# A change to a kernel

A Trainium2 kernel in raw Bass. Each change is traced through the code before it is run; then its result is given, and at the end why.

## The inputs

From the reference program:

~~~python
D_MODEL = 1024
BATCH = 1
SEQ = 256
DEPTH = 1
CHUNK = 64
N_META = 16
Q_BLOCK = 128
ROPE_THETA = 10000.0
NORM_EPS = 1e-6
NEG_INF = -1e30
FOX_HEADS = 8
FOX_HEAD_DIM = 64
DSA_HEADS = 8
Q_RANK = 256
KV_RANK = 128
QK_NOPE_DIM = 64
QK_ROPE_DIM = 32
V_HEAD_DIM = 64
IDX_HEADS = 4
IDX_HEAD_DIM = 64
IDX_ROPE_DIM = 32
IDX_TOPK_MAX = 256
N_EXPERTS = 32
TOP_K = 4
D_EXPERT = D_MODEL
SWIGLU_ALPHA = 1.702
SWIGLU_LIMIT = 7.0
EXPERT_BLOCK = 128
FOX_WIDTH = FOX_HEADS * FOX_HEAD_DIM
DSA_WIDTH = DSA_HEADS * V_HEAD_DIM
IN_SPLITS = (FOX_WIDTH, FOX_WIDTH, FOX_WIDTH, FOX_HEADS, Q_RANK, KV_RANK, QK_ROPE_DIM, IDX_HEAD_DIM, IDX_HEADS, D_MODEL, D_MODEL)
D_IN = sum(IN_SPLITS)
kernel_name = 'hybrid_fox_dsa_moe_meta_layer'
_drawn_inputs = setup_inputs
def setup_inputs(seed: int = 0) -> dict:
    key = jax.random.key(seed)
    ks = jax.random.split(key, 24)
    f32 = jnp.float32
    L = DEPTH
    def nrm(k, shape, scale):
        return jax.random.normal(k, shape, f32) * scale
    def gain(k, shape):
        return 1.0 + 0.02 * jax.random.normal(k, shape, f32)
    return {
        'x': nrm(ks[0], (BATCH, SEQ, D_MODEL), 1.0),
        'meta_tokens': nrm(ks[1], (N_META, D_MODEL), 1.0),
        'norm_mix_g': gain(ks[2], (L, D_MODEL)),
        'w_in': nrm(ks[3], (L, D_MODEL, D_IN), D_MODEL ** -0.5),
        'b_forget': nrm(ks[4], (L, FOX_HEADS), 0.1),
        'q_norm_g': gain(ks[5], (L, Q_RANK)),
        'w_uq': nrm(ks[6], (L, Q_RANK, DSA_HEADS * (QK_NOPE_DIM + QK_ROPE_DIM)), Q_RANK ** -0.5),
        'kv_norm_g': gain(ks[7], (L, KV_RANK)),
        'w_uk': nrm(ks[8], (L, DSA_HEADS, QK_NOPE_DIM, KV_RANK), KV_RANK ** -0.5),
        'w_uv': nrm(ks[9], (L, DSA_HEADS, KV_RANK, V_HEAD_DIM), KV_RANK ** -0.5),
        'w_qidx': nrm(ks[10], (L, Q_RANK, IDX_HEADS * IDX_HEAD_DIM), Q_RANK ** -0.5),
        'kidx_ln_g': gain(ks[11], (L, IDX_HEAD_DIM)),
        'kidx_ln_b': nrm(ks[12], (L, IDX_HEAD_DIM), 0.02),
        'w_branch_a': nrm(ks[13], (L, FOX_WIDTH, D_MODEL), FOX_WIDTH ** -0.5),
        'w_branch_b': nrm(ks[14], (L, DSA_WIDTH, D_MODEL), DSA_WIDTH ** -0.5),
        'w_out': nrm(ks[15], (L, D_MODEL, D_MODEL), D_MODEL ** -0.5),
        'norm_ffn_g': gain(ks[16], (L, D_MODEL)),
        'w_router': nrm(ks[17], (L, D_MODEL, N_EXPERTS), D_MODEL ** -0.5),
        'b_router': nrm(ks[18], (L, N_EXPERTS), 0.01),
        'w_gate_up': nrm(ks[19], (L, N_EXPERTS, D_MODEL, 2 * D_EXPERT), D_MODEL ** -0.5),
        'b_gate_up': nrm(ks[20], (L, N_EXPERTS, 2 * D_EXPERT), 0.01),
        'w_down': nrm(ks[21], (L, N_EXPERTS, D_EXPERT, D_MODEL), D_EXPERT ** -0.5),
        'b_down': nrm(ks[22], (L, N_EXPERTS, D_MODEL), 0.01),
        'norm_final_g': gain(ks[23], (D_MODEL,)),
    }
def setup_inputs(seed=0):
    import zlib
    import numpy as np
    out = dict(_drawn_inputs(seed))
    spreads = {}
    factors = {'kv_norm_g': 3.241, 'b_gate_up': 8.0, 'b_down': 8.0, 'norm_final_g': 2.904}
    for name, (base, spread) in spreads.items():
        noise = np.random.default_rng([zlib.crc32(name.encode()), seed]).standard_normal(out[name].shape)
        drawn = base * np.exp(spread * noise) if base else spread * noise
        out[name] = jnp.asarray(drawn.astype(out[name].dtype))
    for name, factor in factors.items():
        out[name] = (out[name] * factor).astype(out[name].dtype)
    return out
~~~

## The kernel

This version passes the check below. Parts that the changes do not touch are left out, as marked.

~~~python
import concourse.bass as bass
from concourse import mybir
from contextlib import ExitStack
P = 128
D = 1024
SEQ = 256
META = 16
KEYS = META + SEQ
CH = D // P
HEADS = 8
HD = 64
NOPE, ROPE = 64, 32
QK = NOPE + ROPE
QRANK, KVRANK = 256, 128
IH, ID = 4, 64
TOPK_SEL = 64
EXPERTS, TOPK = 32, 4
ARENA = 31800
CAP = 64
PAIRS = EXPERTS // 2
RCOLS = EXPERTS + 2
EPS = 1e-6
NEG = -1e30
RANK0 = 1000.0
TAKEN = -3e38
C_QA, C_KA, C_VA, C_MID = 0, 512, 1024, 1536
MID = 8 + QRANK + KVRANK + ROPE + ID + IH
C_GA = C_MID + MID
C_GB = C_GA + D
D_IN = C_GB + D
M_F, M_CQ, M_CKV, M_KR, M_KI, M_IW = 0, 8, 264, 392, 424, 488
TILES = [(P, META), (P, META + P), (META, 0)]
WIDTH = [META + P, META + 2 * P]
K_ID, K_LT, K_ONE, K_FM, K_CM, K_IOTA, K_COS, K_SIN = 0, 128, 256, 384, 656, 928, 992, 1040
K_THR = 1088
KCOLS = 1092
SLOT = 2048
NSLOT = 8
ESLOT = 16
MIX_LOADS = 24
PAIR_LOADS = 24
UNROLL = 2
TURNS = PAIRS // UNROLL
USES = UNROLL * PAIR_LOADS // ESLOT
LAST_READ = [("mid", 2)] * 2 + [("ka", 1), ("ka", 3), ("qa", 1), ("qa", 3)] + [("va", 2)] * 2 \
    + [("gate", 2 * m + 1) for m in range(8)] + [("ba", 3)] * 2 + [("bb", 3)] * 2 \
    + [None] * 2 + [("out", 1, 1)] * 2
V_MIX, V_FFN, V_Q, V_KV, V_ROWS = 0, 8, 16, 18, 19
def mixer_jobs():
    jobs = ["vec"]
    jobs += [("xT", 0, 0), ("xT", 0, 1), ("xT", 1, 0), ("xT", 1, 1), ("xT", 2, 0)]
    jobs += ["bias", ("mid", 0), ("mid", 1), ("mid", 2)]
    jobs += [("ka", k) for k in range(4)]
    jobs += [("cqT", 0), ("ckvT", 0)]
    jobs += [("qa", k) for k in range(4)]
    jobs += ["ukT", ("kkT", 0), "FT"]
    jobs += [("q", t, n) for t in range(2) for n in range(2)]
    jobs += [("kc", k) for k in range(4)]
    jobs += [("va", 0)]
    jobs += [("qiT", t) for t in range(2)]
    jobs += [("dots", t, h) for t in range(2) for h in range(IH)]
    jobs += [("va", 1), ("va", 2)]
    jobs += [("qT", t, n) for t in range(2) for n in range(2)]
    jobs += [("vb", t) for t in range(3)]
    items = attention_items()
    for i in range(len(items) + 2):
        if i < len(items):
            jobs.append(("S", i))
        if i >= 2:
            jobs.append(("PT", i - 2))
        if i % 2 == 1 and i < len(items):
            jobs.append(("gate", i // 2))
    jobs += [("ba", m) for m in range(4)]
    jobs += [("bb", m) for m in range(4)]
    jobs += [("out", 0, 0), ("out", 0, 1), ("out", 1, 0), ("out", 1, 1)]
    jobs += [("hT", 0, 0), ("hT", 0, 1), ("hT", 1, 0), ("hT", 1, 1)]
    return jobs
def attention_items():
    return [(b, t, h) for b in range(2) for t in range(2) for h in range(HEADS)]
WARM_UP = 4
ROT = 6
def build(nc, x, meta, w_in, b_forget, w_uq, w_uk, w_uv, w_qidx, kln_g, kln_b, w_a, w_b, w_out,
# ... lines 83 to 85 left out
    ALU, ACT, AX = mybir.AluOpType, mybir.ActivationFunctionType, mybir.AxisListType
    JOBS = mixer_jobs()
    JOB = {name: n for n, name in enumerate(JOBS)}
    ITEMS = attention_items()
    ctx = ExitStack()
    with ctx:
        def sb(name, cols, dt=f32):
            return ctx.enter_context(nc.sbuf_tensor(name, [P, cols], dt))
        def sem(name):
            return ctx.enter_context(nc.semaphore(name))
        ring = sb("ring", NSLOT * SLOT)
        kst = sb("kst", KCOLS)
        h1 = sb("h1", 2 * D)
        vraw = sb("vraw", P)
        vT = sb("vT", V_ROWS)
        biasT = sb("biasT", 16 * EXPERTS)
# ... lines 102 to 113 left out
        arena = sb("arena", ARENA)
        at = [0]
        def take(n):
            at[0] += n
            assert at[0] <= ARENA, at[0]
            return arena[:, at[0] - n:at[0]]
# ... lines 120 to 124 left out
        mid = take(3 * MID).rearrange("p (t n) -> p t n", t=3)
# ... lines 126 to 136 left out
        obT = take(4 * SEQ).rearrange("p (c k) -> p c k", c=4)
        at[0] = tail = max(at[0], 15 * D)
        xnT = take(CH * KEYS).rearrange("p (c k) -> p c k", c=CH)
        qcat = take(HEADS * SEQ)
        kcat = take(HEADS * KEYS)
        va = take(3 * 512).rearrange("p (t n) -> p t n", t=3)
# ... lines 143 to 147 left out
        selb = take(2 * KEYS)
        wrk = take(2 * KEYS)
        ukT = take(512)
        assert at[0] - tail >= (ESLOT - NSLOT) * SLOT
        more = arena[:, tail:tail + (ESLOT - NSLOT) * SLOT]
        rel = oaT.rearrange("p c k -> p (c k)")[:, 0:3 * KEYS]
        braw = qcat[0:EXPERTS, :]
        wq = gaS.rearrange("p (c n) -> p c n", c=2)
        qtok = gbS.rearrange("p (t n) -> p t n", t=2)
        rt = xs[:, 2048:2048 + 1024]
        gaS = gaS.rearrange("p (c k) -> p c k", c=CH)
        gbS = gbS.rearrange("p (c k) -> p c k", c=CH)
        qcat = qcat.rearrange("p (h k) -> p h k", h=HEADS)
        kcat = kcat.rearrange("p (h k) -> p h k", h=HEADS)
        isc = isc.rearrange("p (t k) -> p t k", t=2)
# ... lines 163 to 167 left out
        pT = pT.rearrange("p (b t k) -> p b t k", b=4, t=3)
        logf = logf.rearrange("p (a n) -> p a n", a=4)
        at[0] = 0
        hs = take(2 * D).rearrange("p (t n) -> p t n", t=2)
        hT = take(CH * SEQ).rearrange("p (c k) -> p c k", c=CH)
        xg = take(CH * P).rearrange("p (c j) -> p c j", c=CH)
        gl = take(2 * D).rearrange("p (e n) -> p e n", e=2)
        glu = take(2 * 512).rearrange("p (e n) -> p e n", e=2)
        lin = take(2 * 512).rearrange("p (e n) -> p e n", e=2)
        sg = take(2 * 512).rearrange("p (e n) -> p e n", e=2)
        act = take(2 * 512).rearrange("p (e n) -> p e n", e=2)
        yr = take(D)
        pick = take(2 * P).rearrange("p (t j) -> p t j", t=2)
        pickg = take(2 * P).rearrange("p (t j) -> p t j", t=2)
        pickgT = take(2 * P)
        gfin = take(D)
        bdn = take(D)[0:EXPERTS, :]
        which = take(P)[0:EXPERTS, :]
        fin = gl.rearrange("p e n -> p (e n)").rearrange("p (t n) -> p t n", t=2)
        assert at[0] <= tail
        ident = kst[:, K_ID:K_ID + P]
        ltri = kst[:, K_LT:K_LT + P]
        ones = kst[:, K_ONE:K_ONE + P]
# ... lines 191 to 196 left out
        psum = ctx.enter_context(nc.psum_tensor("psum", [P, 8 * 512], f32))
        bank = [psum[:, n * 512:(n + 1) * 512] for n in range(8)]
        def banks(a, b):
            return psum[:, a * 512:b * 512]
        s_x = sem("x_loaded")
        s_vec = sem("vectors_loaded")
        s_idn = sem("identity_loaded")
        s_kst = sem("constants_loaded")
        s_bias = sem("biases_loaded")
        s_mixw = sem("small_mixer_weights_loaded")
        s_late = sem("late_vectors_loaded")
        s_wr = sem("router_loaded")
        s_gfin = sem("final_gain_loaded")
        slot_loaded = [sem(f"slot{n}_loaded") for n in range(ESLOT)]
        slot_used = [sem(f"slot{n}_used") for n in range(ESLOT)]
        last_half = [sem(f"last_chunk_of_expert{e}_loaded") for e in range(2)]
        filled = [sem(f"bank{n}_filled") for n in range(ROT)]
        emptied = [sem(f"bank{n}_emptied") for n in range(ROT)]
        s_clear = sem("pool_cleared")
        s_ss = sem("x_squares_summed")
# ... lines 217 to 277 left out
        def job_bank(name):
            return bank[JOB[name] % ROT]
        def fill_begin(pe, name):
            n = JOB[name]
            if n >= ROT:
                pe.wait_ge(emptied[n % ROT], n // ROT)
        def fill_end(last, name):
            last.then_inc(filled[JOB[name] % ROT], 1)
        def wait_filled(eng, name):
            eng.wait_ge(filled[JOB[name] % ROT], JOB[name] // ROT + 1)
        def empty_end(last, name):
            last.then_inc(emptied[JOB[name] % ROT], 1)
        def wait_emptied(eng, name):
            eng.wait_ge(emptied[JOB[name] % ROT], JOB[name] // ROT + 1)
        def gate_up_done(eng, turn, u, e):
            k = PAIR_LOADS * u + 8 * e + 7
            eng.wait_ge(slot_used[place(k)], turn * USES + (k // ESLOT + 1))
        def down_done(eng, turn, u):
            k = PAIR_LOADS * u + PAIR_LOADS - 1
            eng.wait_ge(slot_used[place(k)], turn * USES + (k // ESLOT + 1))
        def slot(n):
            return ring[:, (n % NSLOT) * SLOT:(n % NSLOT + 1) * SLOT]
        def place(k):
            return (k + NSLOT) % ESLOT
        def eslot(k):
            n = place(k)
            return ring[:, n * SLOT:(n + 1) * SLOT] if n < NSLOT else more[:, (n - NSLOT) * SLOT:(n - NSLOT + 1) * SLOT]
        w_in_v = w_in[0].rearrange("(c p) n -> p c n", p=P)
        def load(sp, n, dst, src):
            if n >= NSLOT:
                wait_filled(sp, LAST_READ[n - NSLOT])
            sp.dma_start(dst, src).then_inc(slot_loaded[n % NSLOT], 16)
        def in_cols(sp, n, col, width):
            load(sp, n, slot(n)[:, 0:CH * width].rearrange("p (c n) -> p c n", c=CH),
                 w_in_v[:, :, col:col + width])
        def in_rows(sp, n, w, row):
            load(sp, n, slot(n).rearrange("p (k n) -> p k n", k=2),
                 w[0, row:row + 2 * P, :].rearrange("(k p) n -> p k n", p=P))
        @block.sync
        def _(sp):
            sp.dma_start(h1[:, 0:D], x[0, 0:P, :]).then_inc(s_x, 16)
            sp.dma_start(h1[:, D:2 * D], x[0, P:2 * P, :]).then_inc(s_x, 16)
            sp.dma_start(xs[0:META, 2 * D:3 * D], meta).then_inc(s_x, 16)
            sp.dma_start(kst[:, 0:P], consts[:, 0:P]).then_inc(s_idn, 16)
# ... lines 322 to 357 left out
            def rest_of_turn(turn, j):
                for kk in range(ESLOT, UNROLL * PAIR_LOADS):
                    sp.wait_ge(slot_used[place(kk)], turn * USES + kk // ESLOT)
                    if kk % PAIR_LOADS == PAIR_LOADS - 2:
                        continue
                    if kk % PAIR_LOADS == PAIR_LOADS - 1:
                        kk -= 1
                    expert_load(j, kk)
            def whole_pass(turn0):
                with sp.Fori(0, TURNS - 1) as j:
                    rest_of_turn(turn0 + j, j)
                    for kk in range(ESLOT):
                        sp.wait_ge(slot_used[place(kk)], (turn0 + j) * USES + USES)
                        expert_load(j + 1, kk)
                rest_of_turn(turn0 + (TURNS - 1), TURNS - 1)
# ... lines 373 to 394 left out
                    sp.dma_start(out[0, t * P:(t + 1) * P, col], fin[:, t, col]).then_inc(s_out, 16)
            sp.wait_ge(s_out, 64)
        @block.gpsimd
        def _(pool):
            nc.gpsimd.memset(st[:], 1.0).then_inc(s_clear, 1)
            nc.gpsimd.memset(mid[:, 2, :], 0.0).then_inc(s_clear, 1)
            pool.dma_start(braw, b_gu[0]).then_inc(s_bias, 16)
            pool.dma_start(kst[:, P:KCOLS], consts[:, P:KCOLS]).then_inc(s_kst, 16)
            for dst, src in ((bfor, b_forget), (klng, kln_g), (klnb, kln_b), (brt, b_router)):
                pool.dma_start(dst[:], src.broadcast_to([P, dst.shape[1]])).then_inc(s_late, 16)
            pool.dma_start(wuk.rearrange("p (k r) -> p k r", k=4),
                           w_uk[0].rearrange("(k a) n r -> (a n) k r", a=2)).then_inc(s_mixw, 16)
            pool.dma_start(wuv.rearrange("p (h v) -> p h v", h=HEADS),
                           w_uv[0].rearrange("h r v -> r h v")).then_inc(s_mixw, 16)
            pool.dma_start(wq[:, :, 0:768], w_uq[0].rearrange("(c p) n -> p c n", p=P)).then_inc(s_mixw, 16)
            pool.dma_start(wq[:, :, 768:1024], w_qidx[0].rearrange("(c p) n -> p c n", p=P)).then_inc(s_mixw, 16)
            pool.dma_start(wr[:].rearrange("p (c e) -> p c e", c=CH),
                           w_router[0].rearrange("(c p) e -> p c e", p=P)).then_inc(s_wr, 16)
            for t in range(2):
                for n in range(2):
                    wait_filled(pool, ("xT", t, n))
            nc.gpsimd.memset(qaT[HD:HD + 1, :, :], 1.0).then_inc(s_clear, 1)
            wait_emptied(pool, "FT")
            for h in range(HEADS):
                pool.dma_start(kaT[HD:HD + 1, h, :], nF[h:h + 1, :]).then_inc(s_nf, 16)
        @block.scalar
        def _(sc):
            row = [0]
            def vec(dram, rows):
                sc.dma_start(vraw[row[0]:row[0] + rows, :],
                             dram.rearrange("a (c p) -> (a c) p", p=P)).then_inc(s_vec, 16)
                row[0] += rows
# ... lines 427 to 432 left out
            sc.wait_ge(s_x, 48)
            sc.activation(xs[:, 0:D], h1[:, 0:D], ACT.Square, accum_out=st[:, 0:1]).then_inc(s_ss, 1)
            sc.wait_ge(s_ms, 1)
            sc.activation(st[:, 3:5], st[:, 3:5], ACT.Sqrt).then_inc(s_sd, 1)
# ... lines 437 to 440 left out
            def copy_out(name, dst, src):
                wait_filled(sc, name)
                empty_end(sc.activation(dst, src, ACT.Copy), name)
            def strips_out(name, dst, width):
                wait_filled(sc, name)
                for j in range(4):
                    ins = sc.activation(dst[0:META, 2, j * width:(j + 1) * width],
                                        job_bank(name)[32 * j:32 * j + META, 0:width], ACT.Copy)
                empty_end(ins, name)
# ... lines 450 to 458 left out
            sc.wait_ge(s_ach, 2)
            sc.activation(e, e, ACT.Ln, bias=1.0).then_inc(s_fl, 1)
            for t in range(3):
                wait_emptied(sc, ("mid", t))
            for t in range(2):
                sc.activation(rel[:, 0, 0:QRANK], mid[:, t, M_CQ:M_CQ + QRANK], ACT.Square,
# ... lines 465 to 472 left out
            def two_heads_out(name, dst, k, width):
                wait_filled(sc, name)
                sc.activation(dst[0:64, 2 * k, :], job_bank(name)[0:64, 0:width], ACT.Copy)
                empty_end(sc.activation(dst[0:64, 2 * k + 1, :], job_bank(name)[64:128, 0:width], ACT.Copy), name)
# ... lines 477 to 508 left out
            def output_tile(n):
                sc.wait_ge(s_pv, 4 * n + 4)
                dst = (oaT if n < 2 else obT)[:, :, (n % 2) * P:(n % 2 + 1) * P]
                sc.activation(dst, bank[6 + n % 2].rearrange("p (c k) -> p c k", c=4), ACT.Copy).then_inc(s_on, 1)
            for i, (b, t, h) in enumerate(ITEMS):
                w = WIDTH[t]
                wait_emptied(sc, ("S", i))
                if i >= 3:
                    wait_filled(sc, ("PT", i - 3))
                sc.activation(pr[:, i % 3, 0:w], sm[:, i % 3, 0:w], ACT.Exp, scale=-1.0,
                              bias=st[:, 16 + i % 3:17 + i % 3],
                              accum_out=rk[:, i:i + 1]).then_inc(s_exp, 1)
                if i % 2 == 1:
                    name = ("gate", i // 2)
                    dst = (gaS if i < 16 else gbS)[:, i // 2 % CH, :]
                    wait_filled(sc, name)
                    empty_end(sc.activation(dst, job_bank(name)[:, 0:SEQ], ACT.Sigmoid), name)
                if i % 8 == 3 and i > 8:
                    output_tile(i // 8 - 1)
            output_tile(3)
            sc.activation(st[:, 60:61], st[:, 61:62], ACT.Sqrt)
            for t in range(2):
                for n in range(2):
                    wait_emptied(sc, ("out", t, n))
                sc.activation(gl[:, 0, 0:D], h1[:, t * D:(t + 1) * D], ACT.Square,
                              accum_out=st[:, 20 + t:21 + t]).then_inc(s_hss, 1)
                sc.wait_ge(s_hms, t + 1)
                sc.activation(st[:, 22 + t:23 + t], st[:, 22 + t:23 + t], ACT.Sqrt).then_inc(s_hsd, 1)
                sc.wait_ge(s_hri, t + 1)
                sc.activation(hs[:, t, :], h1[:, t * D:(t + 1) * D], ACT.Copy,
                              scale=st[:, 22 + t:23 + t]).then_inc(s_hs, 1)
            sc.dma_start(bdn, b_dn[0]).then_inc(s_bdn, 16)
            sc.dma_start(gfin, norm_final_g.rearrange("(a n) -> a n", a=1).broadcast_to([P, D])).then_inc(s_gfin, 16)
            for t in range(2):
                sc.wait_ge(s_rmx, t + 1)
                sc.activation(rk[:, 64 + 32 * t:96 + 32 * t], rk[:, 32 * t:32 * t + 32], ACT.Exp,
                              bias=st[:, 24 + t:25 + t]).then_inc(s_rex, 1)
            sc.wait_ge(s_np, 1)
            n_pass = sc.value_load(npi[0:1, 0:1], min_val=1, max_val=SEQ // CAP)
            with sc.Fori(0, n_pass) as b:
                with sc.Fori(0, TURNS) as j:
                    turn = sc.snap(b * TURNS + j)
                    for u in range(UNROLL):
                        g = turn * UNROLL + u
                        sc.wait_ge(s_pgf, g + 1)
                        sc.activation(pickgT, bank[0][:, 0:2 * P], ACT.Copy).then_inc(s_pgt, 1)
                        for e in range(2):
                            gate_up_done(sc, turn, u, e)
                            sc.activation(gl[:, e, :], banks(2 + 2 * e, 4 + 2 * e), ACT.Copy).then_inc(s_gl, 1)
                            sc.wait_ge(s_glu, g * 2 + (e + 1))
                            sc.activation(sg[:, e, :], glu[:, e, :], ACT.Sigmoid, scale=1.702).then_inc(s_sig, 1)
                        sc.wait_ge(s_dn0, g + 1)
                        sc.activation(yr[:, 0:512], bank[2], ACT.Copy).then_inc(s_y, 1)
                        down_done(sc, turn, u)
                        sc.activation(yr[:, 512:D], bank[3], ACT.Copy).then_inc(s_y, 1)
            sc.activation(st[:, 60:61], st[:, 61:62], ACT.Sqrt)
            for t in range(2):
# ... lines 566 to 571 left out
        def _(dve):
            v = nc.vector
            chain = [0]
            def link(ins):
                chain[0] += 1
                ins.then_inc(s_dch, 1)
                dve.wait_ge(s_dch, chain[0])
            def scaled(dst, src, vec, cols):
                return v.tensor_tensor(dst, src, vec.unsqueeze(2).broadcast_to([P] + cols), ALU.mult)
            def rope4(dst1, dst2, x1, x2, c, s, tmp):
                a, b_, c_, d_ = tmp
                v.tensor_tensor(a, x1, c, ALU.mult)
                v.tensor_tensor(b_, x2, s, ALU.mult)
                v.tensor_tensor(c_, x1, s, ALU.mult)
                link(v.tensor_tensor(d_, x2, c, ALU.mult))
                v.tensor_tensor(dst1, a, b_, ALU.subtract)
                return v.tensor_tensor(dst2, c_, d_, ALU.add)
# ... lines 589 to 592 left out
            def input_scale(n, tiles):
                a, e = tiles[0], tiles[-1] + 1
                dve.wait_ge(s_ss, n + 1)
                v.tensor_scalar(st[:, 3 + a:3 + e], st[:, a:e], 1.0 / D, EPS, ALU.mult,
                                ALU.add).then_inc(s_ms, 1)
                dve.wait_ge(s_sd, n + 1)
                link(v.reciprocal(st[:, 3 + a:3 + e], st[:, 3 + a:3 + e]))
                for t in tiles:
                    rows = TILES[t][0]
                    src = h1[:, t * D:(t + 1) * D] if t < 2 else xs[0:META, 2 * D:3 * D]
                    v.tensor_scalar(xs[0:rows, t * D:(t + 1) * D], src, st[0:rows, 3 + t:4 + t], None,
                                    ALU.mult).then_inc(s_xs, 1)
            def input_features(t):
                rows, col = TILES[t]
                for n in range(2 if t < 2 else 1):
                    name = ("xT", t, n)
                    wait_filled(dve, name)
                    cs = 4 if t < 2 else CH
                    src = job_bank(name)[:, 0:cs * rows].rearrange("p (c k) -> p c k", c=cs)
                    empty_end(scaled(xnT[:, 4 * n:4 * n + cs, col:col + rows], src,
                                     vT[:, V_MIX + 4 * n:V_MIX + 4 * n + cs], [cs, rows]), name)
            input_scale(0, (0, 1))
            wait_filled(dve, "vec")
            empty_end(v.tensor_copy(vT[:], job_bank("vec")[:, 0:V_ROWS]), "vec")
            wait_emptied(dve, "vec")
            input_features(0)
            input_scale(1, (2,))
            input_features(1)
            input_features(2)
            wait_filled(dve, "bias")
            empty_end(v.tensor_copy(biasT[:], job_bank("bias")), "bias")
            dve.wait_ge(s_late, 64)
            for t in range(3):
                wait_emptied(dve, ("mid", t))
            z = logf[:, 0, :].rearrange("p (t h) -> p t h", t=3)
            v.tensor_tensor(z, mid[:, :, M_F:M_F + HEADS], bfor[:].unsqueeze(1).broadcast_to([P, 3, HEADS]),
                            ALU.add).then_inc(s_fz, 1)
            ki = mid[:, :, M_KI:M_KI + ID]
            kc = kk[:, :, 0:ID]
            link(v.tensor_reduce(st[:, 32:35], ki, AX.X, ALU.add))
# ... lines 633 to 718 left out
                    ins = v.tensor_tensor_reduce(out=sm[:, i % 3, 0:w], in0=job_bank(("S", i))[:, 0:w],
                                                 in1=mask, scale=-scale, scalar=3e38, op0=ALU.add,
                                                 op1=ALU.min, accum_out=st[:, 16 + i % 3:17 + i % 3])
# ... lines 722 to 760 left out
            def pick_tile(t, col):
                return v.tensor_tensor(pick[:, t, :].rearrange("p (e j) -> p e j", e=2),
                                       iota.unsqueeze(1).broadcast_to([P, 2, CAP]),
                                       rk3[:, t, col].unsqueeze(2).broadcast_to([P, 2, CAP]), ALU.is_equal)
            def pick_pair(col):
                pick_tile(0, col)
                return pick_tile(1, col)
            def gate_pair(col):
                for t in range(2):
                    ins = v.tensor_tensor(pickg[:, t, :].rearrange("p (e j) -> p e j", e=2),
                                          pick[:, t, :].rearrange("p (e j) -> p e j", e=2),
                                          gt3[:, t, col].unsqueeze(2).broadcast_to([P, 2, CAP]), ALU.mult)
                return ins
            def gathered(n):
                for k in range(2):
                    dve.wait_ge(s_gath, n * 2 + (k + 1))
                    scaled(xg[:, 4 * k:4 * k + 4, :], bank[k].rearrange("p (c j) -> p c j", c=4),
                           vT[:, V_FFN + 4 * k:V_FFN + 4 * k + 4], [4, P]).then_inc(s_xg, 1)
            def add_rows(n):
                for t in range(2):
                    dve.wait_ge(s_sc, n * 2 + (t + 1))
                    half = h1[:, t * D:(t + 1) * D]
                    v.tensor_tensor(half, half, banks(4 + 2 * t, 6 + 2 * t), ALU.add).then_inc(s_acc[t], 1)
# ... lines 784 to 787 left out
            def add_projected(t, n):
                name = ("out", t, n)
                wait_filled(dve, name)
                dst = h1[:, t * D + 512 * n:t * D + 512 * (n + 1)]
                empty_end(v.tensor_tensor(dst, dst, job_bank(name), ALU.add), name)
            def features_out(t, n):
                name = ("hT", t, n)
                wait_filled(dve, name)
                src = job_bank(name).rearrange("p (c k) -> p c k", c=4)
                empty_end(scaled(hT[:, 4 * n:4 * n + 4, t * P:(t + 1) * P], src,
                                 vT[:, V_FFN + 4 * n:V_FFN + 4 * n + 4], [4, P]), name)
            def row_scale(t):
                dve.wait_ge(s_hss, t + 1)
                v.tensor_scalar(st[:, 22 + t:23 + t], st[:, 20 + t:21 + t], 1.0 / D, EPS, ALU.mult,
                                ALU.add).then_inc(s_hms, 1)
                dve.wait_ge(s_hsd, t + 1)
                v.reciprocal(st[:, 22 + t:23 + t], st[:, 22 + t:23 + t]).then_inc(s_hri, 1)
                dve.wait_ge(s_hri, t + 1)
            def choose(t):
                dve.wait_ge(s_rt, t + 1)
                link(v.scalar_tensor_tensor(lg[:, t, :], bank[7 - t][:, 0:EXPERTS], st[:, 22 + t:23 + t],
                                            brt[:], ALU.mult, ALU.add))
                m8 = top8[:, 8 * t:8 * t + 8]
                link(v.max(m8, lg[:, t, :]))
                v.tensor_scalar(st[:, 24 + t:25 + t], m8[:, 0:1], -1.0, None, ALU.mult).then_inc(s_rmx, 1)
                link(v.memset(m8[:, 4:8], 3e38))
                link(v.match_replace(wk[:, 32 * t:32 * t + 32], m8, lg[:, t, :], TAKEN))
                v.tensor_scalar(msk[:, 32 * t:32 * t + 32], wk[:, 32 * t:32 * t + 32], TAKEN / 2, None,
                                ALU.is_lt).then_inc(s_mask, 1)
                dve.wait_ge(s_mask, t + 1)
            def rank_tile(t):
                dve.wait_ge(s_rank, t + 1)
                v.scalar_tensor_tensor(rk3[:, t, 0:EXPERTS], bank[7][:, 64 + 32 * t:96 + 32 * t], RANK0,
                                       msk[:, 32 * t:32 * t + 32], ALU.add, ALU.mult).then_inc(s_rkt, 1)
                dve.wait_ge(s_rkt, t + 1)
                pick_tile(t, slice(0, 2)).then_inc(s_pick0, 1)
# ... lines 824 to 836 left out
            rank_tile(1)
            link(v.tensor_reduce(st[:, 48:49], bank[7][:, 128:160], AX.X, ALU.max))
            link(v.tensor_tensor(st[:, 52:56], thr, st[:, 48:49].broadcast_to([P, SEQ // CAP]), ALU.is_lt))
            link(v.tensor_reduce(st[:, 49:50], st[:, 52:56], AX.X, ALU.add))
# ... lines 841 to 845 left out
            link(v.reciprocal(st[:, 26:28], st[:, 26:28]))
            link(v.tensor_tensor(gt3[:, :, 0:EXPERTS], ex.rearrange("p (t e) -> p t e", t=2),
                                 st[:, 26:28].unsqueeze(2).broadcast_to([P, 2, EXPERTS]), ALU.mult))
            dve.wait_ge(s_pick0, 2)
            gate_pair(slice(0, 2)).then_inc(s_pick, 1)
            link(v.tensor_copy(gt3[:, :, EXPERTS:RCOLS], gt3[:, :, 0:2]))
            link(v.tensor_scalar(rk3[:, :, EXPERTS:RCOLS], rk3[:, :, 0:2], -float(CAP), None, ALU.add))
            dve.wait_ge(s_np, 1)
            n_pass = dve.value_load(npi[0:1, 0:1], min_val=1, max_val=SEQ // CAP)
            bias = biasT[:].rearrange("p (m e) -> p m e", e=EXPERTS)
            STEPS = 9
            with dve.Fori(0, n_pass) as b:
                with dve.Fori(0, TURNS) as j:
                    turn = dve.snap(b * TURNS + j)
                    first = dve.snap(turn * (UNROLL * STEPS) + b)
                    step = [0]
                    def mlink(ins):
                        step[0] += 1
                        ins.then_inc(s_moe, 1)
                        dve.wait_ge(s_moe, first + step[0])
                    for u in range(UNROLL):
# ... lines 867 to 869 left out
                        v.tensor_copy(which.rearrange("p (e j) -> p e j", e=2),
                                      ident[0:EXPERTS, bass.ds(pair, 2)].unsqueeze(2)
                                      .broadcast_to([EXPERTS, 2, CAP]))
                        mlink(pick_pair(bass.ds(pair + 2, 2)))
                        gate_pair(bass.ds(pair + 2, 2)).then_inc(s_pick, 1)
                        for e in range(2):
                            rows = banks(6, 8).rearrange("p (m j) -> p m j", m=8)
                            def with_bias(dst, src, m):
                                return v.tensor_tensor(
                                    dst.rearrange("p (m j) -> p m j", m=8), src,
                                    bias[:, m:m + 8, bass.ds(pair + e, 1)].broadcast_to([P, 8, CAP]), ALU.add)
# ... lines 881 to 886 left out
                            mlink(v.scalar_tensor_tensor(lin[:, e, :], lin[:, e, :], 1.0, glu[:, e, :],
                                                         ALU.add, ALU.mult))
                            v.tensor_tensor(act[:, e, :], lin[:, e, :], sg[:, e, :], ALU.mult).then_inc(s_act, 1)
                        gathered(g + 1)
                        add_rows(g)
# ... lines 892 to 908 left out
        def _(pe):
            mm = nc.tensor.matmul
            tr = nc.tensor.transpose
            def loaded(n):
                pe.wait_ge(slot_loaded[n % NSLOT], 16 * (n // NSLOT + 1))
            def used(last, n):
                last.then_inc(slot_used[place(n)], 1)
            def win(n, width=256):
                return slot(n)[:, 0:CH * width].rearrange("p (c n) -> p c n", c=CH)
            pe.wait_ge(s_clear, 2)
            for _ in range(WARM_UP):
                mm(bank[7][:, 0:MID], mid[:, 2, 0:P], mid[:, 2, :], start=True, stop=True)
            pe.wait_ge(s_idn, 16)
            pe.wait_ge(s_vec, 64)
            fill_end(tr(job_bank("vec")[:, 0:V_ROWS], vraw[0:V_ROWS, :], ident[0:V_ROWS, 0:V_ROWS]), "vec")
            for t, (rows, col) in enumerate(TILES):
                pe.wait_ge(s_xs, t + 1)
                for n in range(2 if t < 2 else 1):
                    name = ("xT", t, n)
                    fill_begin(pe, name)
                    for c in range(4 if t < 2 else CH):
                        ins = tr(job_bank(name)[:, c * rows:(c + 1) * rows],
                                 xs[0:rows, t * D + (4 * n + c) * P:t * D + (4 * n + c + 1) * P],
                                 ident[0:rows, 0:rows])
                    fill_end(ins, name)
            pe.wait_ge(s_bias, 16)
            fill_begin(pe, "bias")
            for m in range(16):
                ins = tr(job_bank("bias")[:, m * EXPERTS:(m + 1) * EXPERTS], braw[:, m * P:(m + 1) * P],
                         ident[0:EXPERTS, 0:EXPERTS])
            fill_end(ins, "bias")
            half = MID // 2
            for t, (rows, col) in enumerate(TILES[0:2]):
                for n in range(2):
                    wait_emptied(pe, ("xT", t, n))
                name = ("mid", t)
                fill_begin(pe, name)
                for s in range(2):
                    loaded(s)
                    for c in range(CH):
                        ins = mm(job_bank(name)[:, s * half:(s + 1) * half], xnT[:, c, col:col + rows],
                                 win(s, half)[:, c, :], start=c == 0, stop=c == CH - 1)
                fill_end(ins, name)
            def meta_strips(name, width, weight):
                fill_begin(pe, name)
                chunks = CH if weight(0, 1) is not None else 1
                for c in range(chunks):
                    for j in range(4):
                        lhs = xnT[:, c, 0:META] if chunks > 1 else ckvT[:, 0:META]
                        ins = mm(job_bank(name)[32 * j:32 * j + META, 0:width], lhs, weight(j, c),
                                 start=c == 0, stop=c == chunks - 1)
                fill_end(ins, name)
            q = MID // 4
            wait_emptied(pe, ("xT", 2, 0))
            meta_strips(("mid", 2), q, lambda j, c: win(j // 2, half)[:, c, (j % 2) * q:(j % 2 + 1) * q])
            def feature_major(name, s, k, cols, width):
                fill_begin(pe, name)
                loaded(s)
                for c in range(CH):
                    ins = mm(job_bank(name)[:, 0:width], win(s)[:, c, k * P:(k + 1) * P],
                             xnT[:, c, cols:cols + width], start=c == 0, stop=c == CH - 1)
                fill_end(ins, name)
# ... lines 971 to 1004 left out
            FT = job_bank("FT")
# ... lines 1006 to 1030 left out
            def fox_values(t):
                name = ("va", t)
                rows, col = TILES[t]
                fill_begin(pe, name)
                for s in range(2):
                    loaded(6 + s)
                    for c in range(CH):
                        ins = mm(job_bank(name)[:, s * 256:(s + 1) * 256], xnT[:, c, col:col + rows],
                                 win(6 + s)[:, c, :], start=c == 0, stop=c == CH - 1)
                fill_end(ins, name)
# ... lines 1041 to 1093 left out
            def transposed(i):
                b, t, h = ITEMS[i]
                name = ("PT", i)
                fill_begin(pe, name)
                pe.wait_ge(s_pn, i + 1)
                for k in range(t + 1):
                    tr(job_bank(name)[:, k * P:(k + 1) * P], pr[:, i % 3, META + k * P:META + (k + 1) * P],
                       ident)
                fill_end(tr(job_bank(name)[0:META, 256:384], pr[:, i % 3, 0:META], ident), name)
# ... lines 1103 to 1150 left out
            def project(t, n, c0, c1):
                name = ("out", t, n)
                if c0 == 0:
                    fill_begin(pe, name)
                for c in range(c0, c1):
                    if t == 0 and n == 0 and c % 2 == 0:
                        pe.wait_ge(s_mg, c // 2 + 1)
                        loaded(20 + c // 2)
                    w = slot(20 + c // 2).rearrange("p (k n) -> p k n", k=2)[:, c % 2, :]
                    ins = mm(job_bank(name), gaS[:, c, t * P:(t + 1) * P], w[:, n * 512:(n + 1) * 512],
                             start=c == 0, stop=c == CH - 1)
                if c1 == CH:
                    fill_end(ins, name)
                return ins
            def residual_features(t, n):
                name = ("hT", t, n)
                fill_begin(pe, name)
                wait_emptied(pe, ("out", t, n))
                for c in range(4):
                    ins = tr(job_bank(name)[:, c * P:(c + 1) * P],
                             h1[:, t * D + (4 * n + c) * P:t * D + (4 * n + c + 1) * P], ident)
                fill_end(ins, name)
            def route(t, n):
                wait_emptied(pe, ("hT", t, n))
                wrv = wr[:].rearrange("p (c e) -> p c e", c=CH)
                for c in range(4 * n, 4 * n + 4):
                    ins = mm(bank[7 - t][:, 0:EXPERTS], hT[:, c, t * P:(t + 1) * P], wrv[:, c, :],
                             start=c == 0, stop=c == CH - 1)
                if n == 1:
                    ins.then_inc(s_rt, 1)
            def gather(k):
                for c in range(4):
                    for t in range(2):
                        ins = mm(bank[k][:, c * P:(c + 1) * P], hs[:, t, (4 * k + c) * P:(4 * k + c + 1) * P],
                                 pick[:, t, :], start=t == 0, stop=t == 1)
                ins.then_inc(s_gath, 1)
            def gather_first(t, k):
                for c in range(4):
                    ins = mm(bank[k][:, c * P:(c + 1) * P], hs[:, t, (4 * k + c) * P:(4 * k + c + 1) * P],
                             pick[:, t, :], start=t == 0 and c == 0, stop=t == 1 and c == 3)
                if t == 1:
                    ins.then_inc(s_gath, 1)
# ... lines 1193 to 1203 left out
            project(1, 1, 4, 6)
            pe.wait_ge(s_wr, 16)
            route(0, 0)
            route(0, 1)
            residual_features(1, 0)
            project(1, 1, 6, 8)
            pe.wait_ge(s_mask, 1)
            mk = [rk[:, 192 + 32 * t:224 + 32 * t] for t in range(2)]
            rb = bank[7]
            mm(rb[:, 64:96], ltri, mk[0], start=True, stop=True)
            mm(rb[:, 96:160], ones, mk[0].unsqueeze(1).broadcast_to([P, 2, EXPERTS]), start=True,
               stop=False).then_inc(s_rank, 1)
            route(1, 0)
            residual_features(1, 1)
            last_jobs = {JOB[name] % ROT: name for name in JOBS[-ROT:]}
            for n in (0, 1):
                wait_emptied(pe, last_jobs[n])
            pe.wait_ge(s_pick0, 1)
            pe.wait_ge(s_hs, 1)
            gather_first(0, 0)
            route(1, 1)
            gather_first(0, 1)
            pe.wait_ge(s_mask, 2)
            mm(rb[:, 96:128], ltri, mk[1], start=False, stop=False)
            mm(rb[:, 128:160], ones, mk[1], start=False, stop=True).then_inc(s_rank, 1)
            pe.wait_ge(s_pick0, 2)
            pe.wait_ge(s_hs, 2)
            gather_first(1, 0)
            gather_first(1, 1)
            for n in range(2, ROT):
                wait_emptied(pe, last_jobs[n])
            def expert_pair(turn, u):
                g = turn * UNROLL + u
                base = PAIR_LOADS * u
                def arrived(k):
                    n = place(base + k)
                    before = MIX_LOADS // NSLOT if n < NSLOT else 0
                    pe.wait_ge(slot_loaded[n], turn * (16 * USES) + 16 * (before + (base + k) // ESLOT + 1))
                def features(e):
                    pe.wait_ge(s_gl, g * 2 + (e + 1))
                    for m in range(CH):
                        ins = tr(bank[6 + m // 4][:, (m % 4) * P:(m % 4 + 1) * P],
                                 gl[:, e, m * P:(m + 1) * P], ident)
                    ins.then_inc(s_tf, 1)
                for e in range(2):
# ... lines 1249 to 1281 left out
                for c, n in [(c, n) for c in range(CH) for n in range(2)]:
                    for e in range(2):
# ... lines 1284 to 1286 left out
                        if c == CH - 1 and n == 0:
                            pe.wait_ge(last_half[e], g * 16 + 16)
                        ins = mm(bank[2 + n][e * CAP:(e + 1) * CAP, :], act[:, e, c * CAP:(c + 1) * CAP],
                                 eslot(base + k)[:, (c % 2) * D + n * 512:(c % 2) * D + (n + 1) * 512],
                                 start=False, stop=c == CH - 1)
# ... lines 1292 to 1295 left out
                for t in range(2):
                    for n in range(2):
                        pe.wait_ge(s_y, g * 2 + (n + 1))
                        ins = mm(bank[4 + 2 * t + n], pickgT[:, t * P:(t + 1) * P],
                                 yr[:, n * 512:(n + 1) * 512], start=True, stop=True)
                    ins.then_inc(s_sc, 1)
            pe.wait_ge(s_bdn, 16)
            pe.wait_ge(s_np, 1)
            n_pass = pe.value_load(npi[0:1, 0:1], min_val=1, max_val=SEQ // CAP)
            with pe.Fori(0, n_pass) as b:
                with pe.Fori(0, TURNS) as j:
                    turn = pe.snap(b * TURNS + j)
                    for u in range(UNROLL):
                        expert_pair(turn, u)
_INS = ['x', 'meta_tokens', 'w_in', 'b_forget', 'w_uq', 'w_uk', 'w_uv', 'w_qidx', 'kidx_ln_g', 'kidx_ln_b',
# ... lines 1311 to 1324 left out
    for t, (rows, col) in enumerate(TILES):
# ... lines 1326 to 1329 left out
def kernel(**inputs):
# ... lines 1331 to 1336 left out
    for name in _INS:
        a = _np.ascontiguousarray(inputs[name])
        arrays[f"in_{name}"] = a
        aps[name] = nc.dram_tensor(f"in_{name}", a.shape, _mybir.dt.from_np(a.dtype), kind="ExternalInput").ap()
    consts = _constants(_np)
    arrays["consts"] = consts
    aps["consts"] = nc.dram_tensor("consts", consts.shape, _mybir.dt.float32, kind="ExternalInput").ap()
    out = nc.dram_tensor("out", (1, SEQ, D), _mybir.dt.float32, kind="ExternalOutput").ap()
# ... lines 1345 to 1352 left out
~~~

## The check

Each version is built for the chip and then run in the instruction-level simulator with its race detector on. The run must end, and the outputs must be finite and agree with the reference within bounds. A version can fail by a data race, a semaphore race, a deadlock, NaN or inf, wrong values, a read of memory that it has not written, or a refusal by the build. The simulator fills memory that was never written with NaN and refuses most reads of bytes that still belong to an earlier tile.

## Change 1, to the kernel above

~~~diff
--- before.py
+++ after.py
@@ -48,8 +48,8 @@
 V_MIX, V_FFN, V_Q, V_KV, V_ROWS = 0, 8, 16, 18, 19
 def mixer_jobs():
     jobs = ["vec"]
-    jobs += [("xT", 0, 0), ("xT", 0, 1), ("xT", 1, 0), ("xT", 1, 1), ("xT", 2, 0)]
-    jobs += ["bias", ("mid", 0), ("mid", 1), ("mid", 2)]
+    jobs += [("xT", 0, 0), ("xT", 0, 1), ("xT", 1, 0), ("xT", 1, 1), ("mid", 0), ("xT", 2, 0)]
+    jobs += [("mid", 1), ("mid", 2)]
     jobs += [("ka", k) for k in range(4)]
     jobs += [("cqT", 0), ("ckvT", 0)]
     jobs += [("qa", k) for k in range(4)]
@@ -151,7 +151,6 @@
         assert at[0] - tail >= (ESLOT - NSLOT) * SLOT
         more = arena[:, tail:tail + (ESLOT - NSLOT) * SLOT]
         rel = oaT.rearrange("p c k -> p (c k)")[:, 0:3 * KEYS]
-        braw = qcat[0:EXPERTS, :]
         wq = gaS.rearrange("p (c n) -> p c n", c=2)
         qtok = gbS.rearrange("p (t n) -> p t n", t=2)
         rt = xs[:, 2048:2048 + 1024]
@@ -171,6 +170,7 @@
         hs = take(2 * D).rearrange("p (t n) -> p t n", t=2)
         hT = take(CH * SEQ).rearrange("p (c k) -> p c k", c=CH)
         xg = take(CH * P).rearrange("p (c j) -> p c j", c=CH)
+        braw = arena[0:EXPERTS, at[0]:at[0] + 2 * D]
         gl = take(2 * D).rearrange("p (e n) -> p e n", e=2)
         glu = take(2 * 512).rearrange("p (e n) -> p e n", e=2)
         lin = take(2 * 512).rearrange("p (e n) -> p e n", e=2)
@@ -204,6 +204,8 @@
         s_kst = sem("constants_loaded")
         s_bias = sem("biases_loaded")
         s_mixw = sem("small_mixer_weights_loaded")
+        s_btf = sem("biases_transposed")
+        s_bT = sem("biases_in_sbuf")
         s_late = sem("late_vectors_loaded")
         s_wr = sem("router_loaded")
         s_gfin = sem("final_gain_loaded")
@@ -398,7 +400,6 @@
         def _(pool):
             nc.gpsimd.memset(st[:], 1.0).then_inc(s_clear, 1)
             nc.gpsimd.memset(mid[:, 2, :], 0.0).then_inc(s_clear, 1)
-            pool.dma_start(braw, b_gu[0]).then_inc(s_bias, 16)
             pool.dma_start(kst[:, P:KCOLS], consts[:, P:KCOLS]).then_inc(s_kst, 16)
             for dst, src in ((bfor, b_forget), (klng, kln_g), (klnb, kln_b), (brt, b_router)):
                 pool.dma_start(dst[:], src.broadcast_to([P, dst.shape[1]])).then_inc(s_late, 16)
@@ -526,11 +527,12 @@
                 if i % 8 == 3 and i > 8:
                     output_tile(i // 8 - 1)
             output_tile(3)
+            sc.dma_start(braw, b_gu[0]).then_inc(s_bias, 16)
             sc.activation(st[:, 60:61], st[:, 61:62], ACT.Sqrt)
             for t in range(2):
                 for n in range(2):
                     wait_emptied(sc, ("out", t, n))
-                sc.activation(gl[:, 0, 0:D], h1[:, t * D:(t + 1) * D], ACT.Square,
+                sc.activation(sg.rearrange("p e n -> p (e n)"), h1[:, t * D:(t + 1) * D], ACT.Square,
                               accum_out=st[:, 20 + t:21 + t]).then_inc(s_hss, 1)
                 sc.wait_ge(s_hms, t + 1)
                 sc.activation(st[:, 22 + t:23 + t], st[:, 22 + t:23 + t], ACT.Sqrt).then_inc(s_hsd, 1)
@@ -543,6 +545,8 @@
                 sc.wait_ge(s_rmx, t + 1)
                 sc.activation(rk[:, 64 + 32 * t:96 + 32 * t], rk[:, 32 * t:32 * t + 32], ACT.Exp,
                               bias=st[:, 24 + t:25 + t]).then_inc(s_rex, 1)
+            sc.wait_ge(s_btf, 1)
+            sc.activation(biasT[:], bank[2], ACT.Copy).then_inc(s_bT, 1)
             sc.wait_ge(s_np, 1)
             n_pass = sc.value_load(npi[0:1, 0:1], min_val=1, max_val=SEQ // CAP)
             with sc.Fori(0, n_pass) as b:
@@ -619,8 +623,6 @@
             input_scale(1, (2,))
             input_features(1)
             input_features(2)
-            wait_filled(dve, "bias")
-            empty_end(v.tensor_copy(biasT[:], job_bank("bias")), "bias")
             dve.wait_ge(s_late, 64)
             for t in range(3):
                 wait_emptied(dve, ("mid", t))
@@ -852,6 +854,7 @@
             link(v.tensor_scalar(rk3[:, :, EXPERTS:RCOLS], rk3[:, :, 0:2], -float(CAP), None, ALU.add))
             dve.wait_ge(s_np, 1)
             n_pass = dve.value_load(npi[0:1, 0:1], min_val=1, max_val=SEQ // CAP)
+            dve.wait_ge(s_bT, 1)
             bias = biasT[:].rearrange("p (m e) -> p m e", e=EXPERTS)
             STEPS = 9
             with dve.Fori(0, n_pass) as b:
@@ -921,7 +924,8 @@
             pe.wait_ge(s_idn, 16)
             pe.wait_ge(s_vec, 64)
             fill_end(tr(job_bank("vec")[:, 0:V_ROWS], vraw[0:V_ROWS, :], ident[0:V_ROWS, 0:V_ROWS]), "vec")
-            for t, (rows, col) in enumerate(TILES):
+            def input_rows(t):
+                rows = TILES[t][0]
                 pe.wait_ge(s_xs, t + 1)
                 for n in range(2 if t < 2 else 1):
                     name = ("xT", t, n)
@@ -931,14 +935,9 @@
                                  xs[0:rows, t * D + (4 * n + c) * P:t * D + (4 * n + c + 1) * P],
                                  ident[0:rows, 0:rows])
                     fill_end(ins, name)
-            pe.wait_ge(s_bias, 16)
-            fill_begin(pe, "bias")
-            for m in range(16):
-                ins = tr(job_bank("bias")[:, m * EXPERTS:(m + 1) * EXPERTS], braw[:, m * P:(m + 1) * P],
-                         ident[0:EXPERTS, 0:EXPERTS])
-            fill_end(ins, "bias")
             half = MID // 2
-            for t, (rows, col) in enumerate(TILES[0:2]):
+            def mid_block(t):
+                rows, col = TILES[t]
                 for n in range(2):
                     wait_emptied(pe, ("xT", t, n))
                 name = ("mid", t)
@@ -949,6 +948,11 @@
                         ins = mm(job_bank(name)[:, s * half:(s + 1) * half], xnT[:, c, col:col + rows],
                                  win(s, half)[:, c, :], start=c == 0, stop=c == CH - 1)
                 fill_end(ins, name)
+            input_rows(0)
+            input_rows(1)
+            mid_block(0)
+            input_rows(2)
+            mid_block(1)
             def meta_strips(name, width, weight):
                 fill_begin(pe, name)
                 chunks = CH if weight(0, 1) is not None else 1
@@ -1207,6 +1211,15 @@
             route(0, 1)
             residual_features(1, 0)
             project(1, 1, 6, 8)
+            def bias_features(m0):
+                for m in range(m0, m0 + 8):
+                    ins = tr(bank[2][:, m * EXPERTS:(m + 1) * EXPERTS], braw[:, m * P:(m + 1) * P],
+                             ident[0:EXPERTS, 0:EXPERTS])
+                return ins
+            last_jobs = {JOB[name] % ROT: name for name in JOBS[-ROT:]}
+            pe.wait_ge(s_bias, 16)
+            wait_emptied(pe, last_jobs[2])
+            bias_features(0)
             pe.wait_ge(s_mask, 1)
             mk = [rk[:, 192 + 32 * t:224 + 32 * t] for t in range(2)]
             rb = bank[7]
@@ -1215,17 +1228,17 @@
                stop=False).then_inc(s_rank, 1)
             route(1, 0)
             residual_features(1, 1)
-            last_jobs = {JOB[name] % ROT: name for name in JOBS[-ROT:]}
-            for n in (0, 1):
-                wait_emptied(pe, last_jobs[n])
             pe.wait_ge(s_pick0, 1)
             pe.wait_ge(s_hs, 1)
+            wait_emptied(pe, last_jobs[0])
             gather_first(0, 0)
+            wait_emptied(pe, last_jobs[1])
             route(1, 1)
             gather_first(0, 1)
             pe.wait_ge(s_mask, 2)
             mm(rb[:, 96:128], ltri, mk[1], start=False, stop=False)
             mm(rb[:, 128:160], ones, mk[1], start=False, stop=True).then_inc(s_rank, 1)
+            bias_features(8).then_inc(s_btf, 1)
             pe.wait_ge(s_pick0, 2)
             pe.wait_ge(s_hs, 2)
             gather_first(1, 0)
@@ -1299,6 +1312,7 @@
                         ins = mm(bank[4 + 2 * t + n], pickgT[:, t * P:(t + 1) * P],
                                  yr[:, n * 512:(n + 1) * 512], start=True, stop=True)
                     ins.then_inc(s_sc, 1)
+            pe.wait_ge(s_bT, 1)
             pe.wait_ge(s_bdn, 16)
             pe.wait_ge(s_np, 1)
             n_pass = pe.value_load(npi[0:1, 0:1], min_val=1, max_val=SEQ // CAP)
~~~

### Trace

1. Hunks in order.
- `mixer_jobs`: "bias" goes, and `("mid", 0)` moves before `("xT", 2, 0)`.
- Layout: `braw` leaves `qcat` for 2048 arena columns where `gl` starts, rows 0 to 31.
- Semaphores `s_btf` and `s_bT` are new.
- Pool loses the `braw` DMA. The Activation queue gains it after `output_tile(3)`.
- The residual square's discarded output moves from `gl[:, 0, 0:D]` to `sg`.
- ScalarE copies `bank[2]` into `biasT`. VectorE loses that copy and waits on `s_bT`.
- PE: `input_rows` and `mid_block` interleave. The bias transposes move to bank 2 in two halves, and the waits on `last_jobs[0]` and `last_jobs[1]` are split. `s_bT` is awaited before the expert loop.

2. Job numbers after the edit.
- vec 0, xT 1 to 4, mid0 5, xT20 6, mid1 7, mid2 8, ka 9 to 12, cqT 13, ckvT 14, qa 15 to 18, ukT 19, kkT 20, FT 21.
- q 22 to 25, kc 26 to 29, va0 30, qiT 31 and 32, dots 33 to 40, va1 and va2 41 and 42, qT 43 to 46, vb 47 to 49.
- Attention adds 32 + 32 + 16 = 80 jobs, 50 to 129. ba is 130 to 133, bb 134 to 137, out 138 to 141, hT 142 to 145.
- Total 146. The last six are out10 at bank 2, out11 at 3, hT00 at 4, hT01 at 5, hT10 at 0 and hT11 at 1.

3. Can the new start stall? `mid_block(0)` waits for xT00 and xT01 to be emptied, counts 1 on banks 1 and 2. `input_features(0)` does that before `input_scale(1, (2,))`. Job 5 is below ROT, so `fill_begin` waits for nothing. xT20 needs bank 0 count 1, posted for "vec". mid1 needs bank 1 count 1, from xT00. mid2, job 8, needs bank 2 count 1, from xT01. ka2, job 11, is the first fill to need mid0 emptied. PE fills in job order here, so counts and order match.

4. Is a removed wait missed? `meta_strips` still follows `wait_emptied(pe, ("xT", 2, 0))`, whose value is 6 // 6 + 1 = 2 on bank 0. PE's old `s_bias` wait protected only the old transposes. Since `braw` no longer occupies `qcat`, the later writers of `qcat` lose a hazard.

5. Middle jobs: every printed user takes its bank from `job_bank` and its count from `JOB`. S(0) is job 50, bank 2, count 8 for its fill and 9 after it. The shift by one keeps producer and consumer equal. `LAST_READ` holds names, so Sync's waits follow.

6. Bank 2 ownership. `wait_emptied(pe, last_jobs[2])` is out10, 140 // 6 + 1 = 24, posted by VectorE's add into `h1`. No job after 140 has residue 2. Between `bias_features(0)` and `bias_features(8)` PE writes banks 6, 7, 0 and 1 only: `route(1, ...)` uses `bank[6]`, rank uses bank 7, hT11 uses bank 1. The halves cover columns 0 to 255 and 256 to 511, exactly one bank. These transposes accumulate nothing, so has_written bits do no harm here.

7. Split waits for banks 0 and 1. `residual_features(1, 1)` fills bank 1, job 145. `gather_first(0, 0)` writes bank 0 after hT10 is emptied. `gather_first(0, 1)` writes bank 1 after `wait_emptied(pe, last_jobs[1])`, which is hT11. The old numbering put hT11 in bank 2; the new one puts it in bank 1, and the moved wait covers that before the first gather write.

8. Is there a cycle through `s_bias`, `s_btf` and `s_bT`? ScalarE issues the DMA before any residual wait, so PE's `pe.wait_ge(s_bias, 16)` needs nothing that PE produces later. `s_btf` follows `pe.wait_ge(s_mask, 2)`, which needs `choose(1)` and so `s_rt` 2, posted by `route(1, 1)` earlier on PE. ScalarE reaches `s_btf` after both `s_rmx` waits, from the same `choose` calls, and has already posted both `s_rex`. `s_bT` then releases VectorE and PE. No cycle appears in the printed lines.

9. Reader of bank 2: `s_btf` sits on the last transpose itself, and the Trainium skill's TensorE page says matmuls complete in program order, so all 16 transposes are down. ScalarE reads PSUM fp32 into SBUF, which is legal. PE's next bank 2 writes are in `expert_pair`, behind `pe.wait_ge(s_bT, 1)`. Those gathers before it use banks 0 and 1. VectorE reads `biasT` in the expert loop only, behind `dve.wait_ge(s_bT, 1)`.

10. `braw` against the expert buffers: hs 2048 + hT 2048 + xg 1024 = 5120, so it spans 5120 to 7167. Of these only `gl` shares the bytes. ScalarE writes `gl` in the loop after `gate_up_done`, whose PE increment follows the bias transposes. The old square wrote `gl` while the DMA would now be filling `braw`; it has moved to `sg`, columns 9216 to 10239.

11. `braw` against the mixer buffers: does a live one hold 5120 to 7167? The DMA follows `sc.wait_ge(s_pv, 16)` inside `output_tile(3)`, so the score and value matmuls, and the VectorE work feeding them, are finished. `gaS`, `gbS`, `oaT` and `obT` remain live. Their `take` lines are left out between `mid` and `obT`. `obT` is the last allocated below `tail`. The passing code wrote 5120 to 6143 and `hT` at 2048 to 4095 while `project(1, ...)` could still read `gaS`. Whether it clears 7168 is not printed.

12. `sg` raises the same question: the t = 0 square waits only for out00 and out01, while PE may read `gaS` for out10 and out11. `gbS`, `oaT` and `obT` are finished by then, because out00 needed all four `s_mg` counts. Only `gaS` matters, and its offset is left out. No printed line shows an overlap with 9216 to 10239.

13. DMA operands: `b_gu[0]` is [32, 2048] fp32 and `braw` is [32, 2048] fp32, with no cast, so the Activation queue may carry it. A [32, 128] transpose against `ident[0:32, 0:32]` gives [128, 32], which matches. The flattened `sg` is [128, 1024], equal to the `h1` half. The arena total does not grow.

14. Weighing: bank counts, semaphore order and operand rules all close. The riskiest new access is the early DMA into `braw`; its attention side is closed by the `s_pv` wait in `output_tile(3)`, and its placement against the gate buffers rests on unprinted offsets. The `sg` write carries the same reservation. No printed line yields a fault, so the forecast is a pass with a remaining chance of a data race from these two writes.

Verdict before the run: it passes the check (chance of passing: 70 in 100).

### Result

The version passed the check.

## Why change 1 passed

A near version failed with a data race:

~~~text
PsumBankConflict: PSUM bank conflict (core 0): PE WRITE(psum) and the earlier Activation READ(psum) both use PSUM bank 2, partitions 0-31, and nothing orders them: the earlier instruction is Activation instruction #144 and engine PE is only synchronized with Activation instructions through #139.
Prior Instruction I-1336 : ACT Activation wait:S[biases_transposed]>=1 out=[dt.float32@biasT_set:[[512, 128], [1, 512]]] in=[dt.float32@psum_set+1024:[[4096, 128], [1, 512]], 0, 1, 0] func=ActivationFunctionType.Copy  update:S[biases_in_sbuf]++1
[cut]
~~~

From that version to this one:

~~~diff
--- before.py
+++ after.py
@@ -1313,4 +1313,5 @@
                                  yr[:, n * 512:(n + 1) * 512], start=True, stop=True)
                     ins.then_inc(s_sc, 1)
+            pe.wait_ge(s_bT, 1)
             pe.wait_ge(s_bdn, 16)
             pe.wait_ge(s_np, 1)
~~~

The easiest place to break is the reuse of PSUM bank 2. ScalarE now empties it with `sc.activation(biasT[:], bank[2], ACT.Copy).then_inc(s_bT, 1)`, outside the job counts, and the expert matmuls then overwrite it. `pe.wait_ge(s_bT, 1)` before PE's expert loop orders the two.

The near version differs by that line alone. Its message names the Activation read that waits on `biases_transposed` and increments `biases_in_sbuf`, against a PE write to bank 2, partitions 0-31. PE was synchronised only through Activation #139, and the copy is #144. The PE instruction is cut from the message; likely it is a first expert matmul, since ScalarE later drains `banks(2 + 2 * e, 4 + 2 * e)`.

Nothing else printed there covers it. `last_jobs[2]` precedes the transposes, `s_bdn` belongs to an earlier DMA, and the printed VectorE order takes `s_np` before `dve.wait_ge(s_bT, 1)`. VectorE's own wait protects `biasT`, not the bank.

The deciding rule comes from the message, and the PSUM page agrees: different engines on one bank and quadrant must be ordered. On the reading side, `s_btf` rides on the last transpose, and PE matmuls complete in program order.

On a chip. No chip run of this version is shown, and a pass in the simulator leaves that open.

The trace in hindsight. The forecast was right. Step 9 decided it: it closed bank 2 with `pe.wait_ge(s_bT, 1)`, the exact line the near version lacks. Recounted: 146 jobs, out10 at job 140 with count 24, `braw` at 5120 to 7167, `sg` at 9216 to 10239. Step 14 ranked the DMA into `braw` as riskiest, while the near failure sat at step 9's wait. Steps 11 and 12 rested on left-out `take` lines, and step 11 also on the unprinted producer of `s_pv`. The clean run of the race detector settles both placement doubts for the simulator only.

To carry over. When a PSUM bank leaves a counted rotation and another engine empties it by hand, check that the engine which next writes the bank is ordered after that read, as here by a wait on the read's semaphore. A wait by the consumer of the copied data, when that is another engine, does not by itself order the bank's next writer.
